# A change to a kernel

A Trainium2 kernel in raw Bass for eight cores. Each change is traced through the code before it is run; then its result is given, and at the end why.

## The inputs

From the reference program:

~~~python
D_MODEL = 2048
BATCH = 8
SEQ = 2048
DEPTH = 1
HEAD_DIM = 64
N_Q_HEADS = D_MODEL // HEAD_DIM
N_KV_HEADS = 4
GQA_GROUP = N_Q_HEADS // N_KV_HEADS
WINDOW = 128
GLA_HEADS = 4
GLA_DK = (D_MODEL // 2) // GLA_HEADS
GLA_DV = D_MODEL // GLA_HEADS
GLA_GATE_RANK = 16
GLA_GATE_NORMALIZER = 16.0
GLA_CHUNK = 64
FFN_HIDDEN = ((8 * D_MODEL // 3 + 255) // 256) * 256
RMS_EPS = 1e-6
MASK_VALUE = -1e30
IN_WIDTHS = (
    N_Q_HEADS * HEAD_DIM,
    N_KV_HEADS * HEAD_DIM,
    N_KV_HEADS * HEAD_DIM,
    GLA_HEADS * GLA_DK,
    GLA_HEADS * GLA_DK,
    GLA_HEADS * GLA_DV,
    GLA_GATE_RANK,
    GLA_HEADS * GLA_DV,
    D_MODEL,
    D_MODEL,
)
D_IN = sum(IN_WIDTHS)
kernel_name = "hybrid_swa_sink_gla_swiglu_block"
def setup_inputs(seed: int = 0) -> dict:
    key = jax.random.key(seed)
    ks = jax.random.split(key, 14)
    f32 = jnp.float32
    def normal(k, shape, scale):
        return jax.random.normal(k, shape, f32) * scale
    return {
        "x": jax.random.normal(ks[0], (BATCH, SEQ, D_MODEL), f32),
        "norm1_w": 1.0 + normal(ks[1], (DEPTH, D_MODEL), 0.02),
        "w_in": normal(ks[2], (DEPTH, D_MODEL, D_IN), D_MODEL ** -0.5),
        "gla_gate_w2": normal(ks[3], (DEPTH, GLA_GATE_RANK, GLA_HEADS * GLA_DK), GLA_GATE_RANK ** -0.5),
        "gla_gate_b": normal(ks[4], (DEPTH, GLA_HEADS * GLA_DK), 0.02),
        "attn_sinks": normal(ks[5], (DEPTH, N_Q_HEADS), 0.5),
        "gla_norm_w": 1.0 + normal(ks[6], (DEPTH, GLA_DV), 0.02),
        "w_out": normal(ks[7], (DEPTH, D_MODEL, D_MODEL), D_MODEL ** -0.5),
        "norm2_w": 1.0 + normal(ks[8], (DEPTH, D_MODEL), 0.02),
        "w_ffn_gate": normal(ks[9], (DEPTH, D_MODEL, FFN_HIDDEN), D_MODEL ** -0.5),
        "w_ffn_up": normal(ks[10], (DEPTH, D_MODEL, FFN_HIDDEN), D_MODEL ** -0.5),
        "w_ffn_down": normal(ks[11], (DEPTH, FFN_HIDDEN, D_MODEL), FFN_HIDDEN ** -0.5),
        "final_norm_w": 1.0 + normal(ks[12], (D_MODEL,), 0.02),
    }
~~~

## The kernel

This version passes the check below. Parts that the changes do not touch are left out, as marked.

~~~python
import numpy as np
import concourse.bass as bass
import concourse.mybir as mybir
from collections import deque
from concourse.bass_utils import run_bass_kernel_spmd
F32 = mybir.dt.float32
BF16 = mybir.dt.bfloat16
AF = mybir.ActivationFunctionType
ALU = mybir.AluOpType
D = 2048
T = 2048
HT = 1024
NTL = HT // 128
KC = D // 128
FF = 5632
HC = FF // 128
# ... lines 17 to 19 left out
EPS = 1e-6
NEG = -30000.0
KB = 1024
CELL = 256
RING = 4
PIECES = (15, 15, 14)
# ... lines 26 to 28 left out
class Sched:
# ... lines 30 to 36 left out
    def op(self, eng, fn, reads=(), writes=(), dma=False, chan=None):
        o = Op()
        o.eng = eng
        o.fn = fn
        o.is_dma = dma
        o.inc = 16 if dma else 1
        o.chan = ("dma", chan) if dma else eng
        o.signal = bool(dma)
        o.count = None
        best = {}
        def add(d):
            if (not d.is_dma) and (not dma) and d.eng == eng and eng == "pe":
                return
            b = best.get(d.chan)
            if b is None or d.seq > b.seq:
                best[d.chan] = d
        for r in reads:
            w = self.last_w.get(r)
            if w is not None:
                add(w)
            if isinstance(r, tuple) and r[0] == "ps":
                for rd in self.readers.get(r, {}).values():
                    if rd.eng != eng:
                        add(rd)
        for r in writes:
            w = self.last_w.get(r)
            if w is not None:
                add(w)
            for rd in self.readers.get(r, {}).values():
                add(rd)
        o.deps = list(best.values())
        lst = self.chan_ops.setdefault(o.chan, [])
        o.seq = len(lst)
        lst.append(o)
        wset = set(writes)
        for r in wset:
            self.last_w[r] = o
            self.readers[r] = {}
        for r in reads:
            if r not in wset:
                self.readers.setdefault(r, {})[o.chan] = o
        self.streams[eng].append(o)
        return o
    def finalize_on(self, eng, ops):
        self.final_waits.append((eng, list(ops)))
    def emit(self):
# ... lines 83 to 92 left out
        for chan, ops in self.chan_ops.items():
# ... lines 94 to 100 left out
            if any_sig:
                sems[chan] = nc.alloc_semaphore(name="sm%d" % nsem)
# ... lines 103 to 107 left out
        with nc.Block() as block:
            for e in ENGS:
# ... lines 110 to 113 left out
                def body(engine, stream=stream, fin=fin):
                    known = {}
                    for o in stream:
                        for d in o.deps:
                            if known.get(d.chan, 0) >= d.count:
                                continue
                            engine.wait_ge(sems[d.chan], d.count)
                            known[d.chan] = d.count
                        ins = o.fn(engine)
                        if o.signal:
                            ins.then_inc(sems[o.chan], o.inc)
                    for d in fin:
                        if known.get(d.chan, 0) >= d.count:
                            continue
                        engine.wait_ge(sems[d.chan], d.count)
# ... lines 129 to 134 left out
        self.off = off
# ... lines 136 to 151 left out
    def k(self, r0=0, r1=None, c0=0, c1=None):
        r1 = self.rows if r1 is None else r1
        c1 = self.w if c1 is None else c1
        out = []
        for r in range(r0, r1):
            b0 = self.off + (r * self.w + c0) * self.es
            b1 = self.off + (r * self.w + c1) * self.es
            out.extend(range(b0 // CELL, (b1 + CELL - 1) // CELL))
        return out
    def f(self, c0, c1):
        b0 = self.off + c0 * self.es
        b1 = self.off + c1 * self.es
        return list(range(b0 // CELL, (b1 + CELL - 1) // CELL))
# ... lines 165 to 167 left out
def build_nc():
    nc = bass.Bass("TRN2", target_bir_lowering=False)
    S = Sched(nc)
    def din(name, shape):
        return nc.dram_tensor(name, list(shape), F32, kind="ExternalInput").ap()
# ... lines 173 to 185 left out
    mk = din("mk", [128, 2, 512])
# ... lines 187 to 198 left out
    def alloc(name, shape, dt, at=None):
        seen[name] = seen.get(name, 0) + 1
        nm = "%s%d" % (name, seen[name])
        if at is None:
            at = cur[0]
            b = Buf(nc, nm, base, at, shape, dt)
            cur[0] = (b.end + CELL - 1) // CELL * CELL
        else:
            b = Buf(nc, nm, base, at, shape, dt)
        assert b.end <= TOTAL, (shape, at, b.end)
        return b
# ... lines 210 to 220 left out
    wsl = [alloc("wsl", [KC, 512], BF16) for _ in range(RING)]
    X = alloc("X", [KC, HT], BF16)
    mT = alloc("mT", [KC, HT], BF16)
    M0 = cur[0]
    MSZ = TOTAL - M0
    assert MSZ >= 76 * KB, MSZ
    ffT = alloc("ffT", [HC, HT], BF16, at=mT.off)
    yX = alloc("yX", [4, D], F32, at=X.off)
    W0 = M0 + 56 * KB
# ... lines 230 to 233 left out
    a_pT = [[alloc("a_pT", [512], BF16, at=c + (12 + b * 4 + j) * KB) for j in range(4)] for b in range(2)]
    a_q = [alloc("a_q", [4, 512], BF16, at=M0 + 40 * KB), alloc("a_q", [4, 512], BF16, at=c + 20 * KB)]
    a_sg = [alloc("a_sg", [4, 512], BF16, at=M0 + 44 * KB), alloc("a_sg", [4, 512], BF16, at=c + 24 * KB)]
    a_tmp = [alloc("a_tmp", [512], F32, at=c + (28 + 2 * j) * KB) for j in range(2)]
    a_t1 = alloc("a_t1", [512], F32, at=c + 32 * KB)
    a_t2 = alloc("a_t2", [512], F32, at=c + 34 * KB)
    maskb = alloc("maskb", [2, 512], BF16, at=c + 36 * KB)
    Sst = [alloc("Sst", [2, 512], F32, at=c + 4 * KB * j) for j in range(2)]
    Sbf = [alloc("Sbf", [2, 512], BF16, at=c + 8 * KB + 2 * KB * j) for j in range(2)]
    g_v = [alloc("g_v", [512], BF16, at=c + (12 + j) * KB) for j in range(4)]
    g_rs = [alloc("g_rs", [512], BF16, at=c + (16 + j) * KB) for j in range(4)]
    g_tmp = [alloc("g_tmp", [512], F32, at=c + (20 + 2 * j) * KB) for j in range(2)]
    g_S2 = [alloc("g_S2", [512], F32, at=c + (24 + 2 * j) * KB) for j in range(2)]
    g_G = [alloc("g_G", [512], BF16, at=c + (28 + j) * KB) for j in range(2)]
    g_ktok = [alloc("g_ktok", [256], BF16, at=c + 30 * KB + 512 * j) for j in range(2)]
    g_attm = [alloc("g_attm", [128], BF16, at=c + 31 * KB + 256 * j) for j in range(2)]
    g_sc = [alloc("g_sc", [3, 2, 8], F32, at=M0 + 75 * KB + 512 + 256 * j) for j in range(2)]
    qd = alloc("qd", [2, HT], BF16, at=M0 + 40 * KB)
    ki = alloc("ki", [2, HT], BF16, at=M0 + 44 * KB)
    eg = alloc("eg", [2, 512], F32, at=M0 + 48 * KB)
    ei = alloc("ei", [2, 512], F32, at=M0 + 52 * KB)
    gm_ = alloc("gm_", [2, 512], F32, at=M0 + 56 * KB)
    gl_ = alloc("gl_", [2, 512], F32, at=M0 + 60 * KB)
    w2b = alloc("w2b", [1024], F32, at=M0 + 64 * KB)
    glrT = alloc("glrT", [HT], F32, at=M0 + 68 * KB)
    gnws = alloc("gnws", [512], F32, at=M0 + 72 * KB)
    scanm = alloc("scanm", [512], BF16, at=M0 + 74 * KB)
    tril = alloc("tril", [128], F32, at=M0 + 75 * KB)
# ... lines 262 to 267 stand in the diff
    xn0 = [alloc("xn0", [D], BF16, at=M0 + 4 * KB * j) for j in range(9)]
    ps = [nc.alloc_psum_tensor("ps%d" % i, [128, 512], F32) for i in range(8)]
    pools = {"m": [0, 1, 2], "s": [3, 4, 5, 6, 7]}
    pix = {"m": 0, "s": 0}
    def bank(p):
        lst = pools[p]
        b = lst[pix[p] % len(lst)]
        pix[p] += 1
        return b
    def trview(b):
        return ps[b][:, 0:256].bitcast(BF16).rearrange("p (a b) -> p a b", a=4)
    stc = [0]
    def scol():
        j = stc[0] % 128
        stc[0] += 1
        return stat.ap[:, j:j + 1], [("st", j)]
    wlist = []
    WQ = {"issued": 0, "used": 0}
    def wkeys(slot, part, nparts):
        return [("w", slot, q) for q in range(4) if q % nparts == part]
    def issue_load():
        i = WQ["issued"]
        if i >= len(wlist):
            return
        slot = i % RING
        parts = wlist[i]
        for p, (dst_fn, src) in enumerate(parts):
            S.op("pool", (lambda e, dst_fn=dst_fn, src=src, slot=slot: e.dma_start(out=dst_fn(wsl[slot].ap), in_=src)),
                 writes=wkeys(slot, p, len(parts)), dma=True, chan=("w", slot, p))
        WQ["issued"] = i + 1
    def take():
        i = WQ["used"]
        WQ["used"] = i + 1
        return i % RING
    def full(w_, src, c0, n=512):
        return [((lambda d, n=n: d[:, :, 0:n]), src[:, :, c0:c0 + n])]
    def wres(slot):
        return [("w", slot, q) for q in range(4)]
    def mm(mms, reads, writes):
        def fn(e):
            ins = None
            for (o_, l_, r_, s0, s1) in mms:
                ins = e.matmul(o_, lhsT=l_, rhs=r_, start=s0, stop=s1)
            return ins
        return S.op("pe", fn, reads=reads, writes=writes)
    def act(out_ap, in_ap, func, reads, writes, **kw):
        S.op("act", lambda e: e.activation(out=out_ap, in_=in_ap, func=func, **kw), reads=reads, writes=writes)
    def tt(eng, out_ap, a, b, op, reads, writes):
        S.op(eng, lambda e: e.tensor_tensor(out=out_ap, in0=a, in1=b, op=op), reads=reads, writes=writes)
    def stt(out_ap, a, sc, b, op0, op1, reads, writes):
        S.op("dve", lambda e: e.scalar_tensor_tensor(out=out_ap, in0=a, scalar=sc, in1=b, op0=op0, op1=op1),
             reads=reads, writes=writes)
    def ts(eng, out_ap, a, s1, s2, op0, op1, reads, writes):
        if s2 is None:
            S.op(eng, lambda e: e.tensor_scalar(out=out_ap, in0=a, scalar1=s1, scalar2=None, op0=op0), reads=reads,
                 writes=writes)
        else:
            S.op(eng, lambda e: e.tensor_scalar(out=out_ap, in0=a, scalar1=s1, scalar2=s2, op0=op0, op1=op1),
                 reads=reads, writes=writes)
    def copy(eng, out_ap, in_ap, reads, writes):
        if eng == "act":
            S.op("act", lambda e: e.copy(out=out_ap, in_=in_ap), reads=reads, writes=writes)
        else:
            S.op(eng, lambda e: e.tensor_copy(out=out_ap, in_=in_ap), reads=reads, writes=writes)
    def memset(eng, ap, v, writes):
# ... lines 333 to 341 stand in the diff
    chain_q = deque()
    side_q = deque()
    def step(q):
        while q:
            try:
                next(q[0])
# ... lines 348 to 356 stand in the diff
                pass
    cst_tmp = alloc("cst_tmp", [2, 128], F32, at=W0)
    S.op("sp", lambda e: e.dma_start(out=nw.ap[:, 0, :], in_=n1), writes=["nw"], dma=True, chan="c0")
    S.op("sp", lambda e: e.dma_start(out=cst_tmp.ap, in_=cst), writes=cst_tmp.all, dma=True, chan="c2")
    S.op("sp", lambda e: e.dma_start(out=nw.ap[:, 1, :], in_=n2), writes=["nw2"], dma=True, chan="c1")
    S.op("sp", lambda e: e.dma_start(out=sinkexp.ap, in_=sink_l), writes=["sinkexp"], dma=True, chan="c3")
    copy("dve", identb.ap, cst_tmp.ap[:, 0, :], cst_tmp.all, ["identb"])
    memset("dve", pconst.ap[:, 0:1], -0.5, ["pconst"])
    memset("dve", onesb.ap, 1.0, ["onesb"])
    for half in range(2):
        wlist.append(full(0, w_in_v, O_AK))
        for kvh in range(4):
            wlist.append(full(0, w_in_v, O_AQ + kvh * 512))
            wlist.append(full(0, w_in_v, O_GA + kvh * 512))
        for h in range(4):
            wlist.append([((lambda d: d[:, :, 0:256]), w_in_v[:, :, O_GQ + h * 256:O_GQ + (h + 1) * 256]),
                          ((lambda d: d[:, :, 256:512]), w_in_v[:, :, O_GK + h * 256:O_GK + (h + 1) * 256])])
            wlist.append(full(0, w_in_v, O_GV + h * 512))
            wlist.append(full(0, w_in_v, O_GR + h * 512))
            wlist.append(full(0, w_in_v, O_GB + h * 512))
        for g in range(4):
            wlist.append(full(0, w_out_v, g * 512))
        for j in range(HC // 2):
            wlist.append([((lambda d: d[:, :, 0:256]), w_g_v[:, :, j * 256:(j + 1) * 256]),
                          ((lambda d: d[:, :, 256:512]), w_u_v[:, :, j * 256:(j + 1) * 256])])
        for g in range(4):
            k0 = 0
            for np_ in PIECES:
                wlist.append([((lambda d, np_=np_: d[:, 0:np_, :]), w_d_v[:, k0:k0 + np_, g * 512:(g + 1) * 512])])
                k0 += np_
# ... lines 387 to 394 stand in the diff
                ins = None
                for j in range(4):
                    k = q * 4 + j
                    ins = e.transpose(out=tv[:, j, :], in_=src[:, k * 128:(k + 1) * 128], identity=identb.ap)
                return ins
            S.op("pe", tr, reads=src_k + ["identb"], writes=[("ps", b)])
            sc = nw.ap[:, nwi, q * 4:(q + 1) * 4].unsqueeze(2).to_broadcast([128, 4, 128])
            tt("dve", X.ap[:, q * 4:(q + 1) * 4, t * 128:(t + 1) * 128], tv, sc, ALU.mult,
               [("ps", b), "nw", "nw2"], X.k(q * 4, q * 4 + 4, t * 128, (t + 1) * 128))
    def norm1_load(half, t, buf):
        r0 = half * HT + t * 128
        S.op("pool", lambda e: e.dma_start(out=buf.ap, in_=x[r0:r0 + 128, :]), writes=buf.all, dma=True,
             chan=("xn", buf.off))
    def norm1_tile(half, t, buf):
        ss, ssk = scol()
        S.op("act", lambda e: e.activation(out=X.ap[:, :, t * 128:(t + 1) * 128],
                                           in_=buf.ap.rearrange("p (a b) -> p a b", a=KC), func=AF.Square,
                                           accum_out=ss), reads=buf.all, writes=xk(t) + ssk)
        r, rk = rstd_pool(ss, ssk, D)
        yield
        ts("dve", buf.ap, buf.ap, r, None, ALU.mult, None, buf.all + rk, buf.all)
        yield
        transposes(buf.ap, buf.all, t, 0)
        yield
    def grp_feat(slot, c0, m, tb, evac):
        b = bank("m")
        mm([(ps[b][0:m, :], wsl[slot].ap[:, k, c0:c0 + m], X.ap[:, k, tb * 512:(tb + 1) * 512], k == 0, k == KC - 1)
# ... lines 422 to 452 left out
    def proj_unit(u, slots):
        kvh, tb = u
        st_ = (kvh * 2 + tb) % 2
# ... lines 456 to 480 left out
    def att_unit(half, u):
        kvh, tb = u
        st_ = (kvh * 2 + tb) % 2
# ... lines 484 to 486 left out
        def front(n):
            kbs = kbs_of(n)
            buf = n % 2
            items = []
            for half_ in range(2):
                hs = slice(half_ * 64, half_ * 64 + 64)
# ... lines 493 to 503 left out
        def back(n):
            kbs = kbs_of(n)
            buf = n % 2
# ... lines 507 to 532 left out
    def gates_pre(h, tb):
        for dk in range(2):
# ... lines 535 to 541 left out
        act(gl_.flat, gl_.flat, AF.Exp, gl_.all, gl_.all, scale=-1.0)
        act(gl_.flat, gl_.flat, AF.Ln, gl_.all, gl_.all, bias=1.0)
        yield
        tt("dve", gm_.flat, gm_.flat, gl_.flat, ALU.subtract, gm_.all + gl_.all, gm_.all)
        for dk in range(2):
            S.op("dve", lambda e, dk=dk: e.tensor_tensor_scan(out=gl_.ap[:, dk, :], data0=scanm.ap,
                                                              data1=gm_.ap[:, dk, :], initial=0.0, op0=ALU.mult,
                                                              op1=ALU.add),
                 reads=scanm.all + gm_.k(dk, dk + 1), writes=gl_.k(dk, dk + 1))
# ... lines 551 to 555 left out
    def gates_fin(h, tb):
        sc = g_sc[h % 2]
        act(eg.flat, gm_.flat, AF.Exp, gm_.all, eg.all, scale=1.0 / 16)
        act(ei.flat, gm_.flat, AF.Exp, gm_.all, ei.all, scale=-1.0 / 16)
        for j, (src, col) in enumerate(((gl_, 127), (gm_, 127), (gl_, 63))):
            v = src.flat.rearrange("p (a b c) -> p a b c", a=2, b=4)[:, :, :, col]
            act(sc.ap[:, j, :, tb * 4:(tb + 1) * 4], v, AF.Exp, src.all, [("gsc", h % 2, j, tb)], scale=1.0 / 16)
    def gates_side(h):
        for _ in gates_pre(h, 0):
            yield
        gates_fin(h, 0)
        yield
        for _ in gates_pre(h, 1):
            yield
    def s_init(half, h):
        st_ = Sst[h % 2]
        if half == 0:
            memset("pool", st_.flat, 0.0, st_.all)
        else:
            spdma(st_.flat, sd[h], [("sd", h)], st_.all, ("sl", h % 2))
    def chain_pair(half, h, t0):
        st_, sb_ = Sst[h % 2], Sbf[h % 2]
        sc = g_sc[h % 2]
        def c1(t):
            tb = t // 4
            cs = slice(t * 128, (t + 1) * 128)
            qk = qd.k(0, 2, t * 128, (t + 1) * 128)
            kk = ki.k(0, 2, t * 128, (t + 1) * 128)
            if half * NTL + t > 0:
# ... lines 585 to 590 stand in the diff
            am = g_attm[t % 2]
            tt("dve", am.ap, ps[b][:, 0:128], tril.ap, ALU.mult, [("ps", b)] + tril.all, am.all)
            b2 = bank("s")
            tv = trview(b2)
            def tr(e):
                ins = None
                for dk in range(2):
                    ins = e.transpose(out=tv[:, dk, :], in_=ki.ap[:, dk, cs], identity=identb.ap)
                return ins
            S.op("pe", tr, reads=kk + ["identb"], writes=[("ps", b2)])
            kt = g_ktok[t % 2]
            copy("act", kt.ap, tv[:, 0:2, :].rearrange("p a b -> p (a b)"), [("ps", b2)], kt.all)
        def c2(t):
# ... lines 604 to 606 left out
            bo = bank("s")
            first = half * NTL + t == 0
            l = [(ps[bo][:, :], am.ap, v.ap, True, first)]
            rd = am.all + v.all
            if not first:
                for dk in range(2):
                    l.append((ps[bo][:, :], qd.ap[:, dk, cs], sb_.ap[:, dk, :], False, dk == 1))
                rd = rd + qd.k(0, 2, t * 128, (t + 1) * 128) + sb_.all
            mm(l, rd, [("ps", bo)])
            G = g_G[t % 2]
# ... lines 617 to 631 stand in the diff
            stt(G.ap, ps[bo][:, :], r, rs.ap, ALU.mult, ALU.mult, [("ps", bo)] + rk + rs.all, G.all)
        def c3(t):
            G = g_G[t % 2]
            b = bank("s")
            tv = trview(b)
            def tr(e):
                ins = None
                for j in range(4):
                    ins = e.transpose(out=tv[:, j, :], in_=G.ap[:, j * 128:(j + 1) * 128], identity=identb.ap)
                return ins
            S.op("pe", tr, reads=G.all + ["identb"], writes=[("ps", b)])
            mk_ = mT.k(h * 4, h * 4 + 4, t * 128, (t + 1) * 128)
            mv = mT.ap[:, h * 4:(h + 1) * 4, t * 128:(t + 1) * 128]
            tt("dve", mv, tv, mv, ALU.add, [("ps", b)] + mk_, mk_)
        a, b_ = t0, t0 + 1
        c1(a)
        yield
        c2(a)
        yield
# ... lines 651 to 658 stand in the diff
            spdma(sd[h], st_.flat, st_.all, [("sd", h)], ("ss", h % 2))
        yield
    def gla_head(half, h):
        slot = take()
        for tb in range(2):
            for dk in range(2):
                def evq(b, dk=dk, tb=tb):
                    stt(qd.ap[:, dk, tb * 512:(tb + 1) * 512], ps[b][:, :], 1.0 / 16, eg.ap[:, dk, :], ALU.mult,
                        ALU.mult, [("ps", b)] + eg.k(dk, dk + 1), qd.k(dk, dk + 1, tb * 512, (tb + 1) * 512))
                grp_feat(slot, dk * 128, 128, tb, evq)
                tick()
            for dk in range(2):
                def evk(b, dk=dk, tb=tb):
                    tt("dve", ki.ap[:, dk, tb * 512:(tb + 1) * 512], ps[b][:, :], ei.ap[:, dk, :], ALU.mult,
                       [("ps", b)] + ei.k(dk, dk + 1), ki.k(dk, dk + 1, tb * 512, (tb + 1) * 512))
                grp_feat(slot, 256 + dk * 128, 128, tb, evk)
                if tb == 1 and dk == 1:
                    issue_load()
                tick()
            if tb == 0:
                gates_fin(h, 1)
        drain(chain_q)
        if h == 0 and half == 0:
            copy("pool", kprev.ap, kT.ap[:, :, HT - 128:HT], kT.k(0, 4, HT - 128, HT), kprev.all)
            copy("pool", vprev.ap, vT.ap[:, NTL - 1, :].rearrange("p (a b) -> p a b", a=4), vT.k(NTL - 1, NTL),
# ... lines 684 to 688 left out
        for p in range(4):
            if p > 0:
                chain_q.append(chain_pair(half, h, 2 * p - 2))
            for t in (2 * p, 2 * p + 1):
                def evv(b, t=t):
                    copy("act", g_v[t % 4].ap, ps[b][:, :], [("ps", b)], g_v[t % 4].all)
                grp_tok(sv, 0, 512, t, evv)
                if t == NTL - 1:
                    issue_load()
                tick()
            for t in (2 * p, 2 * p + 1):
                def evr(b, t=t):
# ... lines 701 to 703 left out
                    stt(rs.ap, tmp.ap, 1.0, ps[b][:, :], ALU.add, ALU.mult, tmp.all + [("ps", b)], rs.all)
                grp_tok(sr, 0, 512, t, evr)
                if t == NTL - 1:
                    issue_load()
                tick()
            for t in (2 * p, 2 * p + 1):
                def evb(b, t=t):
                    tmp = g_tmp[t % 2]
                    rs = g_rs[t % 4]
                    act(tmp.ap, ps[b][:, :], AF.Tanh, [("ps", b)], tmp.all, scale=0.5)
                    stt(rs.ap, tmp.ap, 1.0, rs.ap, ALU.add, ALU.mult, tmp.all + rs.all, rs.all)
                    tt("pool", rs.ap, rs.ap, gnws.ap, ALU.mult, rs.all + gnws.all, rs.all)
                grp_tok(sb2, 0, 512, t, evb)
                if t == NTL - 1:
                    issue_load()
                tick()
# ... lines 720 to 730 stand in the diff
    def norm2_tile(t):
        s_, sk_ = scol()
        S.op("dve", lambda e: e.tensor_reduce(out=s_, in_=ssb.ap[:, t * 4:t * 4 + 4], axis=mybir.AxisListType.X,
                                              op=ALU.add),
             reads=[("ss", t, g) for g in range(4)], writes=sk_)
# ... lines 736 to 742 stand in the diff
        slots = {}
        def xload(i):
# ... lines 745 to 813 stand in the diff
        S.op("dve", lambda e: e.tensor_reduce(out=s_, in_=ssb.ap[:, 32 + t * 4:32 + t * 4 + 4],
# ... lines 815 to 850 stand in the diff
        hs = hsl[j]
        keep = half == 1 and t >= 4
        if keep:
            dst = yX.ap[:, t - 4, g * 512:(g + 1) * 512]
            dk_ = yX.k(t - 4, t - 3, g * 512, (g + 1) * 512)
        else:
            dst, dk_ = hs.ap, hs.all
        tt("dve", dst, ps[b][:, :], hs.ap, ALU.add, [("ps", b)] + hs.all, dk_)
        jk = silu[t % 3]
# ... lines 860 to 935 stand in the diff
         writes=wres(0), dma=True, chan=("w", 0, 0))
    WQ["issued"] = 1
    S.op("pool", lambda e: e.dma_start(out=glrw.ap, in_=w_in_v[:, :, O_GLR:O_GLR + 16]), writes=["glrw"], dma=True,
         chan="glrw")
    for t in range(4, 8):
        norm1_load(0, t, xn0[t])
    for _ in range(3):
        issue_load()
    for t in range(4):
        for _ in norm1_tile(0, t, xn0[t]):
            pass
    for half in range(2):
        if half == 0:
            def n1b():
                for t in range(4, 8):
# ... lines 951 to 961 stand in the diff
        if half == 0:
            act(sinkexp.ap, sinkexp.ap, AF.Exp, ["sinkexp"], ["sinkexp"])
# ... lines 964 to 971 stand in the diff
            slots = (take(), take())
            for tb in range(2):
                proj_unit((kvh, tb), slots)
                drain(chain_q)
                chain_q.append(att_unit(half, (kvh, tb)))
            if kvh == 2:
                side_q.append(gates_side(0))
        drain(side_q)
        for h in range(4):
            gla_head(half, h)
        wout_stage(half)
        ffn_gu(half)
        drain(side_q)
        down_stage(half)
    S.finalize_on("sp", out_dmas)
    S.emit()
    return nc
def _consts():
# ... lines 990 to 994 left out
    mk = np.zeros((128, 2, 512), np.float32)
    mprev = np.where(j > i, 0.0, NEG).astype(np.float32)
    mcur = np.where(j <= i, 0.0, NEG).astype(np.float32)
    mk[:, 0, :] = np.tile(mprev, (1, 4))
    mk[:, 1, :] = np.tile(mcur, (1, 4))
# ... lines 1000 to 1002 left out
def make_in_maps(inputs, ncores=8):
    f = lambda a: np.ascontiguousarray(np.asarray(a, dtype=np.float32))
    x = f(inputs["x"])
    cst, mk = _consts()
# ... lines 1007 to 1038 left out
~~~

## The check

Each version is built for the chip and then run in the instruction-level simulator with its race detector on. The run must end, and the outputs must be finite and agree with the reference within bounds. A version can fail by a data race, a semaphore race, a deadlock, NaN or inf, wrong values, a read of memory that it has not written, or a refusal by the build. The simulator fills memory that was never written with NaN and refuses most reads of bytes that still belong to an earlier tile.

## Change 1, to the kernel above

~~~diff
--- before.py
+++ after.py
@@ -262,6 +262,7 @@
     hboff = [48, 52, 32, 36, 40, 44, 24, 28]
     hb = [alloc("hb", [D], BF16, at=M0 + o_ * KB) for o_ in hboff]
     hsl = [alloc("hsl", [512], F32, at=W0 + 3 * KB + 2 * KB * j) for j in range(4)]
+    hw = [alloc("hw", [512], F32, at=W0 + 3 * KB + 2 * KB * j) for j in range(8)]
     silu = [alloc("silu", [512], BF16, at=W0 + KB * j) for j in range(3)]
     xnr = [alloc("xnr", [D], BF16, at=W0 + 11 * KB + 4 * KB * j) for j in range(2)]
     fnw_sb = alloc("fnw_sb", [D], F32, at=W0 + 11 * KB)
@@ -333,9 +334,9 @@
         S.op(eng, lambda e: e.memset(ap, v), writes=writes)
     def spdma(out_ap, in_ap, reads, writes, chan):
         return S.op("sp", lambda e: e.dma_start(out=out_ap, in_=in_ap), reads=reads, writes=writes, dma=True, chan=chan)
-    def rstd_pool(ss_ap, ss_k, n):
+    def rstd_pool(ss_ap, ss_k, n, f=1.0):
         t_ap, t_k = scol()
-        ts("pool", t_ap, ss_ap, 1.0 / n, EPS, ALU.mult, ALU.add, ss_k, t_k)
+        ts("pool", t_ap, ss_ap, f / n, f * EPS, ALU.mult, ALU.add, ss_k, t_k)
         r_ap, r_k = scol()
         tt("pool", r_ap, t_ap, pconst.ap[:, 0:1], ALU.pow, t_k + ["pconst"], r_k)
         return r_ap, r_k
@@ -348,9 +349,25 @@
                 return
             except StopIteration:
                 q.popleft()
+    par = []
     def tick():
         step(chain_q)
         step(side_q)
+        for gen in list(par):
+            try:
+                next(gen)
+            except StopIteration:
+                par.remove(gen)
+    def drain_par():
+        while par:
+            for gen in list(par):
+                try:
+                    next(gen)
+                except StopIteration:
+                    par.remove(gen)
+    def sleep(n):
+        for _ in range(n):
+            yield
     def drain(q):
         while q:
             for _ in q.popleft():
@@ -387,8 +404,8 @@
     def xk(t):
         return X.k(0, KC, t * 128, (t + 1) * 128)
     XTB = [sum([xk(t) for t in range(tb * 4, tb * 4 + 4)], []) for tb in range(2)]
-    def transposes(src, src_k, t, nwi, gap=False):
-        for q in range(4):
+    def transposes(src, src_k, t, nwi, qs=(0, 1, 2, 3)):
+        for q in qs:
             b = bank("s")
             tv = trview(b)
             def tr(e, q=q, tv=tv):
@@ -585,6 +602,10 @@
                 for dk in range(2):
                     act(sb_.ap[:, dk, :], st_.ap[:, dk, :], AF.Copy, st_.k(dk, dk + 1) + [("gsc", h % 2, 2, tb)],
                         sb_.k(dk, dk + 1), scale=sc.ap[:, 2, dk, t:t + 1])
+            for dk in range(2):
+                s2 = g_S2[dk]
+                ts("pool", s2.ap, st_.ap[:, dk, :], sc.ap[:, 0, dk, t:t + 1], None, ALU.mult, None,
+                   st_.k(dk, dk + 1) + [("gsc", h % 2, 0, tb)], s2.all)
             b = bank("s")
             mm([(ps[b][:, 0:128], ki.ap[:, dk, cs], qd.ap[:, dk, cs], dk == 0, dk == 1) for dk in range(2)], qk + kk,
                [("ps", b)])
@@ -617,15 +638,13 @@
             ss, ssk = scol()
             S.op("act", lambda e: e.activation(out=G.ap, in_=ps[bo][:, :], func=AF.Square, accum_out=ss),
                  reads=[("ps", bo)], writes=G.all + ssk)
-            r, rk = rstd_pool(ss, ssk, 512)
+            r, rk = rstd_pool(ss, ssk, 512, 16.0)
             bus = []
             for dk in range(2):
                 bu = bank("s")
                 bus.append(bu)
                 mm([(ps[bu][:, :], kt.ap[:, dk * 128:(dk + 1) * 128], v.ap, True, True)], kt.all + v.all, [("ps", bu)])
                 s2 = g_S2[dk]
-                ts("pool", s2.ap, st_.ap[:, dk, :], sc.ap[:, 0, dk, t:t + 1], None, ALU.mult, None,
-                   st_.k(dk, dk + 1) + [("gsc", h % 2, 0, tb)], s2.all)
                 stt(st_.ap[:, dk, :], ps[bu][:, :], sc.ap[:, 1, dk, t:t + 1], s2.ap, ALU.mult, ALU.add,
                     [("ps", bu), ("gsc", h % 2, 1, tb)] + s2.all, st_.k(dk, dk + 1))
             rs = g_rs[t % 4]
@@ -651,8 +670,8 @@
         c1(b_)
         yield
         c2(b_)
+        yield
         c3(a)
-        yield
         yield
         c3(b_)
         if t0 == NTL - 2 and half == 0:
@@ -720,11 +739,6 @@
             drain(chain_q)
         drain(side_q)
         chain_q.append(chain_pair(half, h, NTL - 2))
-    RS = {"i": 0}
-    def rslot():
-        j = RS["i"] % 4
-        RS["i"] += 1
-        return j
     def hview(half, t, g):
         r0 = half * HT + t * 128
         return hd[r0:r0 + 128, g * 512:(g + 1) * 512]
@@ -736,7 +750,10 @@
         r, rk = rstd_pool(s_, sk_, D)
         yield
         ts("dve", hb[t].ap, hb[t].ap, r, None, ALU.mult, None, hb[t].all + rk, hb[t].all)
-        transposes(hb[t].ap, hb[t].all, t, 1)
+        yield
+        transposes(hb[t].ap, hb[t].all, t, 1, (0, 1))
+        yield
+        transposes(hb[t].ap, hb[t].all, t, 1, (2, 3))
         yield
     def wout_stage(half):
         seq = [(g, t) for g in range(4) for t in range(NTL)]
@@ -745,69 +762,75 @@
             if i >= len(seq):
                 return
             g, t = seq[i]
-            j = rslot()
-            slots[i] = j
             r0 = half * HT + t * 128
-            spdma(hsl[j].ap, x[r0:r0 + 128, g * 512:(g + 1) * 512], [], hsl[j].all, ("hl", j))
-        for i in range(3):
+            spdma(hw[i % 8].ap, x[r0:r0 + 128, g * 512:(g + 1) * 512], [], hw[i % 8].all, ("hl", i % 8))
+        def hstore(i):
+            if i < 0:
+                return
+            g, t = seq[i]
+            spdma(hview(half, t, g), hw[i % 8].ap, hw[i % 8].all, [("h", half, t, g)], ("hs", i % 8))
+        for i in range(6):
             xload(i)
         slot = None
         for i, (g, t) in enumerate(seq):
             if t == 0:
                 slot = take()
-            if g == 0 and t == 4:
+            if g == 0 and t == 6:
                 drain(chain_q)
             b = bank("m")
             mm([(ps[b][:, :], mT.ap[:, k, t * 128:(t + 1) * 128], wsl[slot].ap[:, k, :], k == 0, k == KC - 1)
                 for k in range(KC)], wres(slot) + mT.k(0, KC, t * 128, (t + 1) * 128), [("ps", b)])
             if t == NTL - 1:
                 issue_load()
-            xload(i + 3)
-            hs = hsl[slots[i]]
+            if i >= 2:
+                xload(i + 4)
+            hs = hw[i % 8]
             tt("dve", hs.ap, ps[b][:, :], hs.ap, ALU.add, [("ps", b)] + hs.all, hs.all)
-            spdma(hview(half, t, g), hs.ap, hs.all, [("h", half, t, g)], ("hs", slots[i]))
+            hstore(i - 1)
             hk = hb[t].f(g * 512, (g + 1) * 512)
             ssc = ssb.ap[:, t * 4 + g:t * 4 + g + 1]
             S.op("act", lambda e, hs=hs, t=t, g=g, ssc=ssc: e.activation(
                 out=hb[t].ap[:, g * 512:(g + 1) * 512], in_=hs.ap, func=AF.Square, accum_out=ssc),
                 reads=hs.all, writes=hk + [("ss", t, g)])
             copy("act", hb[t].ap[:, g * 512:(g + 1) * 512], hs.ap, hs.all, hk)
+            tick()
             if g == 3:
-                side_q.append(norm2_tile(t))
-            step(chain_q)
-            if g == 0:
-                step(chain_q)
-            step(side_q)
+                par.append(norm2_tile(t))
+        hstore(len(seq) - 1)
     def ffn_gu(half):
         n = [0]
-        for j in range(HC // 2):
-            slot = take()
-            if j == 1 and half == 1:
+        sls = [take(), take()]
+        order = [(j, sub, 0) for j in range(2) for sub in range(2)]
+        order += [(j, sub, 1) for j in range(2) for sub in range(2)]
+        order += [(j, sub, tb) for j in range(2, HC // 2) for sub in range(2) for tb in range(2)]
+        for j, sub, tb in order:
+            if (j, sub, tb) == (0, 0, 1):
+                drain_par()
+            if (j, sub, tb) == (2, 0, 0) and half == 1:
                 load_fnw()
                 for t in range(NTL):
-                    side_q.append(final_tile(0, t))
-            order = [(0, 0), (1, 0), (0, 1), (1, 1)] if j == 0 else [(0, 0), (0, 1), (1, 0), (1, 1)]
-            for sub, tb in order:
-                hc = j * 2 + sub
-                if (sub, tb) == (0, 1) and j == 0:
-                    drain(side_q)
-                bg, bu = bank("m"), None
-                mm([(ps[bg][:, :], wsl[slot].ap[:, k, sub * 128:(sub + 1) * 128],
-                     X.ap[:, k, tb * 512:(tb + 1) * 512], k == 0, k == KC - 1) for k in range(KC)],
-                   wres(slot) + XTB[tb], [("ps", bg)])
-                sl = silu[n[0] % 3]
-                n[0] += 1
-                act(sl.ap, ps[bg][:, :], AF.Silu, [("ps", bg)], sl.all)
-                tick()
-                bu = bank("m")
-                mm([(ps[bu][:, :], wsl[slot].ap[:, k, 256 + sub * 128:256 + (sub + 1) * 128],
-                     X.ap[:, k, tb * 512:(tb + 1) * 512], k == 0, k == KC - 1) for k in range(KC)],
-                   wres(slot) + XTB[tb], [("ps", bu)])
-                tt("dve", ffT.ap[:, hc, tb * 512:(tb + 1) * 512], ps[bu][:, :], sl.ap, ALU.mult,
-                   [("ps", bu)] + sl.all, ffT.k(hc, hc + 1, tb * 512, (tb + 1) * 512))
-                if (sub, tb) == (1, 1):
-                    issue_load()
-                tick()
+                    side_q.append(final_tile(t))
+            if (sub, tb) == (0, 0) and j >= 2:
+                sls.append(take())
+            slot = sls[j]
+            hc = j * 2 + sub
+            bg = bank("m")
+            mm([(ps[bg][:, :], wsl[slot].ap[:, k, sub * 128:(sub + 1) * 128],
+                 X.ap[:, k, tb * 512:(tb + 1) * 512], k == 0, k == KC - 1) for k in range(KC)],
+               wres(slot) + XTB[tb], [("ps", bg)])
+            sl = silu[n[0] % 3]
+            n[0] += 1
+            act(sl.ap, ps[bg][:, :], AF.Silu, [("ps", bg)], sl.all)
+            tick()
+            bu = bank("m")
+            mm([(ps[bu][:, :], wsl[slot].ap[:, k, 256 + sub * 128:256 + (sub + 1) * 128],
+                 X.ap[:, k, tb * 512:(tb + 1) * 512], k == 0, k == KC - 1) for k in range(KC)],
+               wres(slot) + XTB[tb], [("ps", bu)])
+            tt("dve", ffT.ap[:, hc, tb * 512:(tb + 1) * 512], ps[bu][:, :], sl.ap, ALU.mult,
+               [("ps", bu)] + sl.all, ffT.k(hc, hc + 1, tb * 512, (tb + 1) * 512))
+            if (sub, tb) == (1, 1):
+                issue_load()
+            tick()
     out_dmas = []
     def final_rstd(half, t):
         s_, sk_ = scol()
@@ -815,36 +838,47 @@
                                               axis=mybir.AxisListType.X, op=ALU.add),
              reads=[("ssy", t, g) for g in range(4)], writes=sk_)
         return rstd_pool(s_, sk_, D)
+    def final_stt(dst, dk_, r, rk, g):
+        stt(dst, dst, r, fnw_sb.ap[:, g * 512:(g + 1) * 512], ALU.mult, ALU.mult,
+            dk_ + rk + fnw_sb.f(g * 512, (g + 1) * 512), dk_)
+    def final_store(half, t, g, src, sk_, chan):
+        r0 = half * HT + t * 128
+        out_dmas.append(spdma(out[r0:r0 + 128, g * 512:(g + 1) * 512], src, sk_, [("out", half, t, g)], chan))
+    def final_tile(t):
+        r, rk = final_rstd(0, t)
+        for g in range(4):
+            spdma(hsl[g].ap, hview(0, t, g), [("h", 0, t, g)], hsl[g].all, ("hl", g))
+            yield
+        for _ in sleep(2):
+            yield
+        for g in range(4):
+            final_stt(hsl[g].ap, hsl[g].all, r, rk, g)
+            yield
+            final_store(0, t, g, hsl[g].ap, hsl[g].all, ("hs", g))
+        for _ in sleep(3):
+            yield
     tail_ring = []
-    def final_tile(half, t):
-        r, rk = final_rstd(half, t)
-        yield
-        r0 = half * HT + t * 128
+    def tail_loads(t):
+        for g in range(3):
+            q = (3 * t + g) % 8
+            spdma(tail_ring[q].ap, hview(1, t, g), [("h", 1, t, g)], tail_ring[q].all, ("tl", q))
+    def tail_final(t, hslot):
+        r, rk = final_rstd(1, t)
+        yield
         for g in range(4):
-            if half == 1:
-                j = 4 + g
-                hs = tail_ring[g]
+            if t >= 4:
+                src, sk_ = yX.ap[:, t - 4, g * 512:(g + 1) * 512], yX.k(t - 4, t - 3, g * 512, (g + 1) * 512)
+                ch = ("yo", t, g)
+            elif g == 3:
+                src, sk_, ch = hsl[hslot].ap, hsl[hslot].all, ("hs", hslot)
             else:
-                j = rslot()
-                hs = hsl[j]
-            spdma(hs.ap, hview(half, t, g), [("h", half, t, g)], hs.all, ("hl", j))
-            stt(hs.ap, hs.ap, r, fnw_sb.ap[:, g * 512:(g + 1) * 512], ALU.mult, ALU.mult,
-                hs.all + rk + fnw_sb.f(g * 512, (g + 1) * 512), hs.all)
-            od = spdma(out[r0:r0 + 128, g * 512:(g + 1) * 512], hs.ap, hs.all, [("out", half, t, g)], ("hs", j))
-            out_dmas.append(od)
-            if g % 2:
-                yield
-    def final_tile_sb(half, t):
-        r, rk = final_rstd(half, t)
-        yield
-        r0 = half * HT + t * 128
-        for g in range(4):
-            yk = yX.k(t - 4, t - 3, g * 512, (g + 1) * 512)
-            ya = yX.ap[:, t - 4, g * 512:(g + 1) * 512]
-            stt(ya, ya, r, fnw_sb.ap[:, g * 512:(g + 1) * 512], ALU.mult, ALU.mult,
-                yk + rk + fnw_sb.f(g * 512, (g + 1) * 512), yk)
-            od = spdma(out[r0:r0 + 128, g * 512:(g + 1) * 512], ya, yk, [("out", half, t, g)], ("yo", t, g))
-            out_dmas.append(od)
+                q = (3 * t + g) % 8
+                src, sk_, ch = tail_ring[q].ap, tail_ring[q].all, ("ts", q)
+            final_stt(src, sk_, r, rk, g)
+            final_store(1, t, g, src, sk_, ch)
+        if t in (0, 1):
+            yield
+            tail_loads(t + 2)
     def load_fnw():
         spdma(fnw_sb.ap, fnw, [], fnw_sb.all, "fnw")
     def down_evac(half, t, g, b, j):
@@ -860,76 +894,83 @@
         ssc = ssb.ap[:, 32 + t * 4 + g:32 + t * 4 + g + 1]
         S.op("act", lambda e: e.activation(out=jk.ap, in_=dst, func=AF.Square, accum_out=ssc), reads=dk_,
              writes=jk.all + [("ssy", t, g)])
-        if not keep:
+        if not keep and not (half == 1 and g == 3):
             spdma(hview(half, t, g), hs.ap, hs.all, [("h", half, t, g)], ("hs", j))
+    def norm1_one(t):
+        buf = xnr[t % 2]
+        norm1_load(1, t, buf)
+        for _ in sleep(7):
+            yield
+        ss, ssk = scol()
+        S.op("act", lambda e: e.activation(out=X.ap[:, :, t * 128:(t + 1) * 128],
+                                           in_=buf.ap.rearrange("p (a b) -> p a b", a=KC), func=AF.Square,
+                                           accum_out=ss), reads=buf.all, writes=xk(t) + ssk)
+        r, rk = rstd_pool(ss, ssk, D)
+        for _ in sleep(2):
+            yield
+        ts("dve", buf.ap, buf.ap, r, None, ALU.mult, None, buf.all + rk, buf.all)
+        for _ in sleep(2):
+            yield
+        for q in range(4):
+            transposes(buf.ap, buf.all, t, 0, (q,))
+            yield
     def down_stage(half):
+        pools["m"], pools["s"] = [0, 1, 2, 3, 4], [5, 6, 7]
         seq = [(g, t) for g in range(4) for t in range(NTL)]
-        slots = {}
         def hload(i):
-            if i >= len(seq) or i in slots:
-                return
-            g, t = seq[i]
-            j = rslot()
-            slots[i] = j
-            spdma(hsl[j].ap, hview(half, t, g), [("h", half, t, g)], hsl[j].all, ("hl", j))
+            if i < len(seq):
+                g, t = seq[i]
+                spdma(hsl[i % 4].ap, hview(half, t, g), [("h", half, t, g)], hsl[i % 4].all, ("hl", i % 4))
         for i in range(3):
             hload(i)
+        offs = (0, PIECES[0], PIECES[0] + PIECES[1])
+        np3 = len(PIECES)
+        def part(p, t, b, slot):
+            np_, k0 = PIECES[p], offs[p]
+            mm([(ps[b][:, :], ffT.ap[:, k0 + q, t * 128:(t + 1) * 128], wsl[slot].ap[:, q, :],
+                 (p == 0 and q == 0), (p == np3 - 1 and q == np_ - 1)) for q in range(np_)],
+               wres(slot) + ffT.k(k0, k0 + np_, t * 128, (t + 1) * 128), [("ps", b)])
         for g in range(3):
-            k0 = 0
-            for p, np_ in enumerate(PIECES):
-                slot = take()
-                last = p == len(PIECES) - 1
+            sl = [take() for _ in PIECES]
+            if g == 0 and half == 0:
                 for t in range(NTL):
-                    mm([(ps[t][:, :], ffT.ap[:, k0 + q, t * 128:(t + 1) * 128], wsl[slot].ap[:, q, :],
-                         (p == 0 and q == 0), (last and q == np_ - 1)) for q in range(np_)],
-                       wres(slot) + ffT.k(k0, k0 + np_, t * 128, (t + 1) * 128), [("ps", t)])
-                    if last:
-                        i = g * NTL + t
-                        if t == NTL - 1:
+                    side_q.append(norm1_one(t))
+            for tg in (0, 4):
+                bs = [bank("m") for _ in range(4)]
+                for p in range(np3):
+                    for t in range(tg, tg + 4):
+                        part(p, t, bs[t - tg], sl[p])
+                        if tg == 4 and t == NTL - 1:
                             issue_load()
-                        down_evac(half, t, g, t, slots[i])
-                        hload(i + 3)
-                    elif t == NTL - 1:
-                        issue_load()
-                k0 += np_
+                        if p == np3 - 1:
+                            i = g * NTL + t
+                            down_evac(half, t, g, bs[t - tg], i % 4)
+                            hload(i + 3)
+                        tick()
         sl = [take() for _ in PIECES]
-        if half == 0:
-            for t in range(2):
-                norm1_load(1, t, xnr[t])
-            def n1side():
-                for t in range(NTL):
-                    for _ in norm1_tile(1, t, xnr[t % 2]):
-                        yield
-                    if t + 2 < NTL:
-                        norm1_load(1, t + 2, xnr[t % 2])
-            side_q.append(n1side())
-        else:
+        if half == 1:
             fr = [q for q in range(RING) if q not in sl][0]
-            tail_ring.extend([alloc("tail", [512], F32, at=wsl[fr].off + 2 * KB * q) for q in range(4)])
+            tail_ring.extend([alloc("tail", [512], F32, at=wsl[fr].off + 2 * KB * q) for q in range(8)])
             memset("pool", tail_ring[0].ap, 0.0, wres(fr) + sum([q.all for q in tail_ring], []))
+            tail_loads(0)
+            tail_loads(1)
         for t in range(NTL):
             b = bank("m")
-            k0 = 0
-            for p, np_ in enumerate(PIECES):
-                mm([(ps[b][:, :], ffT.ap[:, k0 + q, t * 128:(t + 1) * 128], wsl[sl[p]].ap[:, q, :],
-                     (p == 0 and q == 0), (p == len(PIECES) - 1 and q == np_ - 1)) for q in range(np_)],
-                   wres(sl[p]) + ffT.k(k0, k0 + np_, t * 128, (t + 1) * 128), [("ps", b)])
-                k0 += np_
+            for p in range(np3):
+                part(p, t, b, sl[p])
                 if t == NTL - 1:
                     issue_load()
                 if p < 2:
                     tick()
             i = 3 * NTL + t
-            down_evac(half, t, 3, b, slots[i])
+            down_evac(half, t, 3, b, i % 4)
+            if half == 1:
+                par.append(tail_final(t, i % 4))
+            tick()
             hload(i + 3)
-            tick()
-            if half == 1:
-                if t >= 4:
-                    side_q.append(final_tile_sb(half, t))
-                elif t == 3:
-                    for q in range(4):
-                        side_q.append(final_tile(half, q))
         drain(side_q)
+        drain_par()
+        pools["m"], pools["s"] = [0, 1, 2], [3, 4, 5, 6, 7]
     for t in range(4):
         norm1_load(0, t, xn0[t])
     S.op("pool", lambda e: e.dma_start(out=wsl[0].ap[:, :, :], in_=w_in_v[:, :, O_AK:O_AK + 512]),
@@ -951,11 +992,9 @@
                     for _ in norm1_tile(0, t, xn0[t]):
                         yield
             side_q.append(n1b())
-        mkt = alloc("mkt", [2, 512], F32, at=M0 + 48 * KB)
         memset("dve", glrT.ap[0:17, :], 1.0, glrT.all)
         S.op("sp", lambda e: e.dma_start(out=w2b.ap[0:17, :], in_=w2b_d), writes=w2b.all, dma=True, chan="w2b")
         S.op("sp", lambda e: e.dma_start(out=gnws.ap, in_=gnw), writes=gnws.all, dma=True, chan="gnw")
-        ts("dve", gnws.ap, gnws.ap, 0.25, None, ALU.mult, None, gnws.all, gnws.all)
         S.op("sp", lambda e: e.dma_start(out=tril.ap, in_=cst[:, 1, :]), writes=tril.all, dma=True, chan="tril")
         memset("dve", scanm.ap, 1.0, scanm.all)
         memset("dve", scanm.ap.rearrange("p (a b) -> p a b", a=4)[:, :, 0:1], 0.0, scanm.all)
@@ -964,8 +1003,7 @@
         kvs = take()
         kv_stage(half, 0, kvs)
         drain(side_q)
-        spdma(mkt.ap, mk, [], mkt.all, "mk")
-        copy("dve", maskb.ap, mkt.ap, mkt.all, maskb.all)
+        S.op("pool", lambda e: e.dma_start(out=maskb.ap, in_=mk), writes=maskb.all, dma=True, chan="mk")
         kv_stage(half, 1, kvs)
         issue_load()
         for kvh in range(4):
~~~

### Trace

1. Hunks in order.
 - `hw`: eight F32 [512] views, `W0 + 3 KB + 2 KB*j`.
 - `rstd_pool` gains `f`.
 - `par`, `drain_par` and `sleep` are added; `tick` also advances every `par` generator.
 - `transposes` takes `qs`.
 - `chain_pair`: the `g_S2` product moves from `c2` to `c1`; rstd uses 16.0; `c3(a)` follows a yield.
 - `norm2_tile` is split into more steps.
 - `wout_stage`: eight slots, late stores, drain at t==6.
 - `ffn_gu`: new order, two slots taken at once.
 - Final norm is rewritten, with an 8-slot tail ring and `hsl` kept for g 3.
 - `down_stage`: pools 0-4 and 5-7, groups of four tiles, `norm1_one`.
 - `gnws` scaling is removed; `maskb` is loaded by a Pool DMA.

2. Space for `hw`. W0 is M0+56 KB, so the slots span M0+59 to M0+75 KB. `tril` starts at 75 and `g_sc` at 75.5, so the last chain pair's operands are untouched. `gm_`, `gl_`, `w2b`, `glrT`, `gnws` and `scanm` are overlaid, but their readers are in `gla_head` and the gates, issued earlier. These views carry byte-cell keys from `k` or `f`, so overlaps become waits. MSZ is at least 76 KB; it fits.

3. Does rstd with f=16 keep the value? (16·ss/512 + 16·EPS)^-0.5 is one quarter of the old r. The removed line multiplied `gnws` by 0.25, and `gnws` enters the same product. The result is equal.

4. Does `c1` read the right state for `g_S2`? Order is c1(a), c2(a), c1(b), c2(b). The `stt` into `st_` for a precedes c1(b), so each product uses the state before its own tile. S2 is overwritten by c1(b) after the `stt` in c2(a) read it. `c1` binds `tb` and reads `sc`; in half 1 it already read `st_` for `sb_`, so the state must exist by then. The call of `s_init` is in left-out lines; nothing printed moves it. The operands are SBUF, legal for Pool.

5. Later drain in `wout_stage`: does `hb` overwrite chain operands? hb[4] is at M0+40, exactly `qd`, and hb[5] at 44 is `ki`. One chain step is issued per tick: i=0 c1(6), i=1 c2(6), i=2 c1(7), i=3 c2(7), i=4 c3(6), i=5 c3(7). hb[4] is written at i=4, before its tick but after c2(7), the last reader of `qd` and `ki`. hb[6] and hb[7] come after `drain(chain_q)` at t==6, which also puts c3(6) and c3(7) ahead of the matmuls reading those `mT` columns. hb[2], hb[3] lie at 32-40 and hb[0], hb[1] at 48-56 over `eg`, `ei`; the value of `c` is left out, but the printed `g_` buffers end at c+32 KB. The tight count holds.

6. `hw` ring. Loads 0-5 come first; i=2 loads 6, i=3 loads 7, i=4 loads 8 into slot 0. Slot 0's store was issued by `hstore(0)` at i=1. In general load i+4 reuses the slot of i-4, stored at i-3. At i=27 load 31 is issued; the final `hstore(31)` closes the run. On ("hl", j) the next load waits on the store, which follows the add, which waited on the previous load, so one increment is outstanding. Slots 0-3 share bytes with `hsl` under the same channels. Slots 4-7 are linked across halves through the `xnr` and gate-buffer writes on the same cells.

7. Is X complete before `ffn_gu` reads tb 0? `norm2_tile(3)` joins `par` after the tick of i=27. Ticks 28, 29, 30, 31 give rstd, scale, quarters 0-1, quarters 2-3. Tile 3 is therefore issued exactly in time; tiles 0-2 earlier. Tb 1 is first read at (0,0,1), right after `drain_par()`. Until then `ffT` rows 0-3 take 8 KB of old `mT`, away from `hb`.

8. Weight slots. In `ffn_gu` the load after (0,1,1) overwrites sls[0], whose last use that is; (1,1,1) does the same for sls[1], and for j≥2 the (1,1) item is last. In `down_stage` three slots are taken; with tg=4, t=7 piece 0 is finished before its load, then pieces 1 and 2. Matching `issued % RING` is preserved, since issue order equals take order.

9. PSUM in `down_stage`. Four groups are open at once, in four distinct banks of 0-4; transposes between them use 5-7. A `first_mm` clears bits only in its own bank, as the Trainium skill's PSUM page says, so groups do not disturb each other. Reuse waits on the ("ps", b) readers. Pools are restored after both drains.

10. `norm1_one` in half 0 writes X and `xnr`. X's last FFN reads precede; `yX` is used only with half 1. `xnr` at W0+11..19 is clear of `hsl` (3..11) and `silu`. `fnw_sb` shares those bytes only in half 1. Eight tiles need about 120 ticks and 96 exist, so `drain(side_q)` finishes the rest.

11. Tail, half 1. Slots: t0 0,1,2; t1 3,4,5; t2 6,7,0; t3 1,2,3. `tail_loads(2)` is issued on the third step of `tail_final(0)`, after slots 0-2 were stored; `tail_loads(3)` likewise after t1. `tail_final(2)` reads slots only later. Is hsl[0], unstored at g 3, overwritten by hload(28)? That load comes at the end of i=25; `tail_final(0)` took its second step, the product and store, at i=25's p=0 tick. The later load waits on that store. The ring's 16 KB is one `wsl` slot; the `memset` writes `wres(fr)` and all tail keys, so every load waits for PE to leave it. At the last takes wlist is exhausted (issued N, used N-3), so no load lands there.

12. `final_tile` for half 0 uses `hsl` and `fnw_sb`, loaded after `drain_par`; the drain after `ffn_gu` ends it before `hload`. Each `hsl` reload waits on the prior store. `ssb` columns 32+ still hold half 0's sums.

13. `maskb`: an F32 to BF16 cast by a Pool DMA is legal, since the skill's DMA page ties casts to SWDGE. It writes both [2,512] rows before attention. Left-out calls to `rslot` or `gap` cannot be seen. New channels number some 24 on the printed names.

14. Deps always point to earlier trace entries, so no cycle can form. The riskiest access is hb[4] over `qd` at i=4, closed by c2(7) at i=3's tick; next is `norm2_tile(3)`, finished at i=31. No fault was found; a pass is expected.

Verdict before the run: it passes the check (chance of passing: 88 in 100).

### Result

The version passed the check. It also gave the right result on a Trainium2 chip.

## Why change 1 passed

A near version read memory that it had not written, or went out of bounds:

~~~text
RuntimeError: Attempt to read data for sbuf tensor xnr2_139 (id: 102) accessed memory that's potentially conflicting with
  - hw7_133 (line 143, 
~~~

From that version to this one:

~~~diff
--- before.py
+++ after.py
@@ -897,23 +897,22 @@
         if not keep and not (half == 1 and g == 3):
             spdma(hview(half, t, g), hs.ap, hs.all, [("h", half, t, g)], ("hs", j))
-    def norm1_bg():
-        for t in range(NTL):
-            buf = xnr[t % 2]
-            norm1_load(1, t, buf)
-            for _ in sleep(7):
-                yield
-            ss, ssk = scol()
-            S.op("act", lambda e: e.activation(out=X.ap[:, :, t * 128:(t + 1) * 128],
-                                               in_=buf.ap.rearrange("p (a b) -> p a b", a=KC), func=AF.Square,
-                                               accum_out=ss), reads=buf.all, writes=xk(t) + ssk)
-            r, rk = rstd_pool(ss, ssk, D)
-            for _ in sleep(2):
-                yield
-            ts("dve", buf.ap, buf.ap, r, None, ALU.mult, None, buf.all + rk, buf.all)
-            for _ in sleep(2):
-                yield
-            for q in range(4):
-                transposes(buf.ap, buf.all, t, 0, (q,))
-                yield
+    def norm1_one(t):
+        buf = xnr[t % 2]
+        norm1_load(1, t, buf)
+        for _ in sleep(7):
+            yield
+        ss, ssk = scol()
+        S.op("act", lambda e: e.activation(out=X.ap[:, :, t * 128:(t + 1) * 128],
+                                           in_=buf.ap.rearrange("p (a b) -> p a b", a=KC), func=AF.Square,
+                                           accum_out=ss), reads=buf.all, writes=xk(t) + ssk)
+        r, rk = rstd_pool(ss, ssk, D)
+        for _ in sleep(2):
+            yield
+        ts("dve", buf.ap, buf.ap, r, None, ALU.mult, None, buf.all + rk, buf.all)
+        for _ in sleep(2):
+            yield
+        for q in range(4):
+            transposes(buf.ap, buf.all, t, 0, (q,))
+            yield
     def down_stage(half):
         pools["m"], pools["s"] = [0, 1, 2, 3, 4], [5, 6, 7]
@@ -935,5 +934,6 @@
             sl = [take() for _ in PIECES]
             if g == 0 and half == 0:
-                side_q.append(norm1_bg())
+                for t in range(NTL):
+                    side_q.append(norm1_one(t))
             for tg in (0, 4):
                 bs = [bank("m") for _ in range(4)]
~~~

`op` stores `o.fn = fn`, and `emit` calls `ins = o.fn(engine)` only after the whole trace exists. A lambda written inside a loop that captures the loop's variables with no default arguments therefore sees the loop's last values, while its `reads` and `writes` were fixed at trace time. This rule comes from the code.

The Square in the background norm captures `t`, `buf` and `ss` with no default arguments. It is right here because `def norm1_one(t):` gives each tile its own frame, and `side_q.append(norm1_one(t))` makes eight of them.

In the near version one `norm1_bg` frame ran `for t in range(NTL):`. At emit every Square there would use t=7, `xnr[1]` and the last `ss`. Its first Square, traced when only `xnr[0]` had been loaded, thus read `xnr[1]`.

The message fits: by the counter in `alloc`, `xnr2` is `xnr[1]` at W0+15 KB, and `hw7` is `hw[6]`, at W0+3+12 = W0+15 KB. Those bytes still belonged to the `wout_stage` slot. `norm1_load`, `ts` and `transposes` take arguments, so they bound correctly in both versions.

The trace in hindsight. The forecast was right. Step 10 decided the place, but it checked only bytes and ticks (120 needed, 96 present, both correct) and never asked when the lambda binds `t`, `buf` and `ss`.

Step 5: "`g_` buffers end at c+32 KB": those at `c` end at 31 KB + 2·256 B, so c+31.5 KB. Also step 5, "c2(7), the last reader of `qd` and `ki`": in the printed lines c2 reads `qd` but not `ki`, whose last reader is c1(7), one tick earlier, so the count still holds.

Step 13: "New channels number some 24": the removed `j = 4 + g` already used ("hl", 4-7) and ("hs", 4-7), so ("tl", q) and ("ts", q) give 16.

Steps 4, 5 and 13 lean on left-out lines (the `s_init` call, the value of `c`, any other `rslot` or `gap` call); the pass settles these.

To carry over. Where a recorded op's lambda runs only at emit, check, for each one built inside a loop or a generator's loop, that the loop's variables are bound by a default argument or by a frame of their own.
